# A change to a kernel

A Trainium2 kernel in Tile for eight cores. Each change is traced through the code before it is run; then its result is given, and at the end why.

## The inputs

From the reference program:

~~~python
D_MODEL = 2048
BATCH = 1
SEQ = 256
DEPTH = 1
ATTN_WIDTH = D_MODEL // 2
ATTN_HEAD_DIM = 128
N_ATTN_HEADS = ATTN_WIDTH // ATTN_HEAD_DIM
SSM_WIDTH = D_MODEL - ATTN_WIDTH
SSM_HEAD_DIM = 64
N_SSM_HEADS = SSM_WIDTH // SSM_HEAD_DIM
N_SSM_GROUPS = 2
SSM_HEADS_PER_GROUP = N_SSM_HEADS // N_SSM_GROUPS
D_STATE = 128
SSM_CONV = 4
SSM_CHUNK = 256
SSM_CONV_CH = SSM_WIDTH + 2 * N_SSM_GROUPS * D_STATE
MOBA_BLOCK = 256
MOBA_TOPK = 3
MOBA_Q_CHUNK = 32
REL_BUCKETS = 32
REL_MAX_DIST = 128
FFN_DIM = 5632
FFN_CONV = 3
IN_COLS = 3 * ATTN_WIDTH + 2 * SSM_WIDTH + 2 * N_SSM_GROUPS * D_STATE + N_SSM_HEADS
EPS = 1e-6
kernel_name = 'hymba_moba_ssd_convffn_adaln'
_drawn_inputs = setup_float32
def setup_float32(seed: int = 0) -> dict:
    key = jax.random.key(0)
    ks = jax.random.split(key, 24)
    f32 = jnp.float32
    nrm = lambda k, shape, sc: jax.random.normal(k, shape, f32) * sc
    dt0 = jnp.exp(jax.random.uniform(ks[10], (DEPTH, N_SSM_HEADS), f32)
                  * (math.log(0.1) - math.log(0.001)) + math.log(0.001))
    return {
        'x': nrm(ks[0], (BATCH, SEQ, D_MODEL), 1.0),
        'c': nrm(ks[1], (BATCH, D_MODEL), 1.0),
        'w_ada': nrm(ks[2], (DEPTH, D_MODEL, 6 * D_MODEL), 0.5 * D_MODEL ** -0.5),
        'b_ada': nrm(ks[3], (DEPTH, 6 * D_MODEL), 0.01),
        'norm_mix_g': 1.0 + nrm(ks[4], (DEPTH, D_MODEL), 0.05),
        'w_in': nrm(ks[5], (DEPTH, D_MODEL, IN_COLS), D_MODEL ** -0.5),
        'rel_bias': nrm(ks[6], (REL_BUCKETS, N_ATTN_HEADS), 0.2),
        'attn_norm_g': 1.0 + nrm(ks[7], (DEPTH, ATTN_WIDTH), 0.05),
        'conv_ssm_w': nrm(ks[8], (DEPTH, SSM_CONV, SSM_CONV_CH), SSM_CONV ** -0.5),
        'conv_ssm_b': nrm(ks[9], (DEPTH, SSM_CONV_CH), 0.01),
        'dt_bias': dt0 + jnp.log(-jnp.expm1(-dt0)),
        'a_log': jnp.log(jax.random.uniform(ks[11], (DEPTH, N_SSM_HEADS), f32, 1.0, 16.0)),
        'd_skip': 1.0 + nrm(ks[12], (DEPTH, N_SSM_HEADS), 0.1),
        'ssm_norm_g': 1.0 + nrm(ks[13], (DEPTH, SSM_WIDTH), 0.05),
        'w_out': nrm(ks[14], (DEPTH, ATTN_WIDTH + SSM_WIDTH, D_MODEL), (ATTN_WIDTH + SSM_WIDTH) ** -0.5),
        'norm_ffn_g': 1.0 + nrm(ks[15], (DEPTH, D_MODEL), 0.05),
        'w_up': nrm(ks[16], (DEPTH, D_MODEL, 2 * FFN_DIM), D_MODEL ** -0.5),
        'conv_ffn_w': nrm(ks[17], (DEPTH, FFN_CONV, 2 * FFN_DIM), FFN_CONV ** -0.5),
        'conv_ffn_b': nrm(ks[18], (DEPTH, 2 * FFN_DIM), 0.01),
        'w_down': nrm(ks[19], (DEPTH, FFN_DIM, D_MODEL), FFN_DIM ** -0.5),
        'final_norm_g': 1.0 + nrm(ks[20], (D_MODEL,), 0.05),
    }
def setup_float32(seed=0):
    import zlib
    import numpy as np
    out = dict(_drawn_inputs(seed))
    spreads = {}
    factors = {'b_ada': 3.818,
     'norm_mix_g': 3.261,
     'rel_bias': 2.914,
     'attn_norm_g': 5.412,
     'conv_ssm_b': 21.467,
     'd_skip': 111.785,
     'ssm_norm_g': 4.974,
     'norm_ffn_g': 3.674,
     'conv_ffn_b': 8.0}
    for name, (base, spread) in spreads.items():
        noise = np.random.default_rng([zlib.crc32(name.encode()), seed]).standard_normal(out[name].shape)
        drawn = base * np.exp(spread * noise) if base else spread * noise
        out[name] = __import__('jax').numpy.asarray(drawn.astype(out[name].dtype))
    for name, factor in factors.items():
        out[name] = (out[name] * factor).astype(out[name].dtype)
    return out
def setup_inputs():
    return {k: jnp.asarray(v).astype(jnp.bfloat16) for k, v in setup_float32(0).items()}
~~~

## The kernel

This version passes the check below. Parts that the changes do not touch are left out, as marked.

~~~python
import math
import ml_dtypes
import numpy as np
import concourse.bass as bass
from concourse import mybir
BF = mybir.dt.bfloat16
F32 = mybir.dt.float32
AF = mybir.ActivationFunctionType
OP = mybir.AluOpType
AX = mybir.AxisListType
ET = mybir.EngineType
NEG = -1.0e30
EPS = 1e-6
D = 2048
S = 256
KT = 16
FF = 5632
FS = 704
GROUPS = [list(range(8))]
def input_shard_spec():
    c8 = ("core_a", "core_b", "hbm")
    c4 = ("core_b", "hbm")
# ... lines 23 to 37 left out
    ident = np.eye(128, dtype=np.float32)
    flip = np.ascontiguousarray(ident[::-1])
    ones = np.ones((128, 128), np.float32)
    upper = (i[:, None] <= i[None, :]).astype(np.float32)
    big = np.concatenate([ident, flip, upper, ones, upper], axis=1)
    hot = np.zeros((33, 384), np.float32)
# ... lines 44 to 62 left out
def kernel(tc, ins, outs):
# ... lines 64 to 68 left out
    u_d = nc.dram_tensor("u_scratch", [2, 384], BF)
    x, c = ins["x"], ins["c"]
    w_ada, w_in, w_up = ins["w_ada"], ins["w_in"], ins["w_up"]
    w_out, w_down = ins["w_out"], ins["w_down"]
    pid = nc.partition_id()
    sync_dep = mybir.DependencyInfo(mybir.DependencyClass.Sync, mybir.DependencyReason.DATA)
# ... lines 75 to 78 left out
    ):
        cnt = [0]
        def T(shape, dt=BF, name=None, tag=None, **kw):
            cnt[0] += 1
            nm = name or f"t{cnt[0]}"
            return sb.tile(shape, dt, name=nm, tag=tag or nm, **kw)
        def PS(dt=F32, name=None):
            cnt[0] += 1
            return psp.tile([128, 512 if dt == F32 else 1024], dt, name=name or f"p{cnt[0]}", tag="bank")
        dn = [accp.tile([128, 512], F32, name=f"dn{i}") for i in range(2)]
        def busy(n):
            for _ in range(n):
                nc.tensor.matmul(dn[1][:, 0:512], ident, big[:, 0:512], start=True, stop=True)
        weights = []
        def wload(out, in_, eng=None, depth=3):
            i = (eng or nc.sync).dma_start(out=out, in_=in_)
            if depth and len(weights) >= depth:
                tc.add_manual_dep(i.ins, weights[-depth].ins.name, sync_dep, reason="pace")
            weights.append(i)
            return i
# ... lines 99 to 102 left out
        ident = big[:, 0:128]
        flip = big[:, 128:256]
        upper = big[:, 256:384]
        ones = big[:, 384:512]
# ... lines 107 to 109 left out
        ada = {}
        def load_ada(kind, depth):
            t = T([128, KT, 256], name=f"ada{kind}", tag="ada", bufs=3)
            for h in range(4):
                wload(t[:, 4 * h : 4 * h + 4, :], ada_src[:, 4 * h : 4 * h + 4, kind, bass.ds(pid * 256, 256)], depth=depth)
            ada[kind] = t
        x_sb = T([128, 2, D], name="x_sb", tag="x0")
# ... lines 117 to 126 left out
        nc.scalar.dma_start(out=rows1[14:16, :], in_=ins["norm_ffn_g"][0].rearrange("(i p) -> i p", p=128))
        a = pid // 4
        j4 = pid % 4
        g2 = j4 // 2
        w_in_t = w_in[0].rearrange("(k p) c -> p k c", p=128)
        win = T([128, KT, 768], name="win", tag="A")
        wdt = T([128, KT, 4], name="wdt")
        off = [
            pid * 256 + a * 2048,
            pid * 256 + a * 2048 + 1024,
            nc.s_assert_within((1 - a) * (j4 * 256) + a * (g2 * 128 + 3072) + 2048, 2048, 5248, skip_runtime_bounds_check_because="pid is in range(8)"),
            nc.s_assert_within((1 - a) * (j4 * 256) + a * (g2 * 128 + 3200) + 2176, 2176, 5504, skip_runtime_bounds_check_because="pid is in range(8)"),
        ]
        wid = [256, 256, 128, 128]
        pos = [0, 256, 512, 640]
        nc.gpsimd.dma_start(out=wdt[:], in_=w_in_t[:, :, bass.ds(j4 * 4 + 5632, 4)])
        for s_ in (0, 2, 3, 1):
            nh = wid[s_] // 64
            for h in range(nh):
                kk = KT // nh
                wload(
                    win[:, kk * h : kk * h + kk, pos[s_] : pos[s_] + wid[s_]],
                    w_in_t[:, kk * h : kk * h + kk, bass.ds(off[s_], wid[s_])],
                )
        hot = T([33, 384], name="hot")
        rel = T([33, 2], name="rel")
        nc.gpsimd.memset(rel[:], 1.0)
        nc.gpsimd.dma_start(out=hot[:], in_=hot_d[:, :])
        nc.gpsimd.dma_start(out=rel[0:32, :], in_=ins["rel_bias"][:, :])
        rows2 = T([24, 128], name="rows2")
        cw = ins["conv_ssm_w"][0]
        cb = ins["conv_ssm_b"]
        nc.gpsimd.dma_start(out=rows2[0:8, :], in_=cw[:, bass.ds(j4 * 256, 256)].rearrange("t (i p) -> t i p", p=128))
        nc.gpsimd.dma_start(out=rows2[8:12, :], in_=cw[:, bass.ds(g2 * 128 + 1024, 128)])
        nc.gpsimd.dma_start(out=rows2[12:16, :], in_=cw[:, bass.ds(g2 * 128 + 1280, 128)])
        nc.gpsimd.dma_start(out=rows2[16:18, :], in_=cb[0:1, bass.ds(j4 * 256, 256)].rearrange("o (i p) -> (o i) p", p=128))
        nc.gpsimd.dma_start(out=rows2[18:19, :], in_=cb[0:1, bass.ds(g2 * 128 + 1024, 128)])
        nc.gpsimd.dma_start(out=rows2[19:20, :], in_=cb[0:1, bass.ds(g2 * 128 + 1280, 128)])
        nc.gpsimd.dma_start(out=rows2[20:22, :], in_=ins["attn_norm_g"][0].rearrange("(i p) -> i p", p=128))
        nc.gpsimd.dma_start(out=rows2[22:24, :], in_=ins["ssm_norm_g"][0].rearrange("(i p) -> i p", p=128))
        hv = T([128, 3, 4], name="hv")
        for i, nm in enumerate(("dt_bias", "a_log", "d_skip")):
            nc.gpsimd.dma_start(out=hv[:, i, :], in_=bass.AP(ins[nm], 0, [[0, 128], [1, 4]]))
        xo = T([128, 2, 256], name="xo")
        nc.gpsimd.dma_start(out=xo[:], in_=x[0].rearrange("(i p) d -> p i d", p=128)[:, :, bass.ds(pid * 256, 256)])
        def columns(rows, n, name, dt=F32):
            p = PS(BF)
            nc.tensor.transpose(p[:, 0:n], rows[0:n, :], ident[0:n, 0:n])
            t = T([128, n], dt, name=name)
            nc.vector.tensor_copy(t[:], p[:, 0:n])
            return t
        def mod_dots(kind):
            p = PS()
            for i in range(2):
                for k in range(KT):
                    nc.tensor.matmul(p[:, i : i + 1], ada[kind][:, k, 128 * i : 128 * i + 128], sc[:, k : k + 1], start=(k == 0), stop=(k == KT - 1))
            return p
        def mod_vec(kind):
            p = mod_dots(kind)
            t = T([128, 2], F32, name=f"mod{kind}")
            nc.vector.tensor_tensor(t[:], p[:, 0:2], v1[:, 2 * kind : 2 * kind + 2], op=OP.add)
            return t
        def gather(dst, src, pattern):
            with tc.collective(replica_groups=GROUPS, shared_outs=[dst], sems=1) as cc:
                (recv,) = cc.sems
                inc = cc.remote_dma_broadcast_einops(dst, src, remote_sem=recv, repeat=pattern)
                cc.wait_inc(recv, inc, acquire=[dst])
        def gathers(*triples):
            with tc.collective(replica_groups=GROUPS, shared_outs=[t[0] for t in triples], sems=len(triples)) as cc:
                incs = [cc.remote_dma_broadcast_einops(d, s_, remote_sem=cc.sems[n], repeat=p_) for n, (d, s_, p_) in enumerate(triples)]
                for n, inc in enumerate(incs):
                    cc.wait_inc(cc.sems[n], inc, acquire=[triples[n][0]])
        sc = T([128, 16], name="sc")
        ce = T([128, 16], F32, name="ce")
        gs = T([128, 2, 2], F32, name="gs")
        gsa = T([128, 8, 2, 2], F32, name="gsa")
        junk = T([128, D], name="junk", tag="wo")
        junk2 = T([128, D], name="junk2", tag="ev3")
        ss = T([128, 2], F32, name="ss")
        rs = T([128, 2], F32, name="rs")
        eps_t = T([128, 1], F32, name="eps_t")
        xT = T([128, KT, S], name="xT", tag="H", bufs=2)
        hT = T([128, KT, S], name="hT", tag="H", bufs=2)
        scr = T([128, 8 * 2 * 258], name="scr", tag="E2")
        dg = scr[:, 0:2048].rearrange("p (i c) -> p i c", i=16)
        u_sb = T([2, 384], name="u_sb")
        bias_r = T([128, 2, 256], name="bias_r")
        xoT = T([128, 2, S], name="xoT")
        pad = T([128, 4, 4 + S], name="pad")
        identf = T([128, 128], F32, name="identf")
        with tc.manual_schedule(engines={ET.PE, ET.Activation, ET.DVE, ET.Pool}):
            nc.vector.memset(eps_t[:], EPS)
            nc.gpsimd.memset(pad[:], 0.0)
            nc.gpsimd.tensor_copy(identf[:], ident)
            nc.scalar.preload_act_table_set("natural_log_exp_and_others")
            pc = PS(BF)
            nc.tensor.transpose(pc[:, 0:16], c_sb[:], ident[0:16, 0:16])
            nc.scalar.activation(ce[:], pc[:, 0:16], AF.Exp, scale=-1.0)
            nc.vector.tensor_scalar(ce[:], ce[:], 1.0, None, op0=OP.add)
            nc.vector.reciprocal(ce[:], ce[:])
            nc.vector.tensor_tensor(sc[:], ce[:], pc[:, 0:16], op=OP.mult)
            busy(12)
            nc.scalar.activation(junk[:], x_sb[:, 0, :], AF.Square, accum_out=ss[:, 0:1])
            nc.vector.scalar_tensor_tensor(junk2[:], x_sb[:, 1, :], 1.0, x_sb[:, 1, :], op0=OP.mult, op1=OP.mult, accum_out=ss[:, 1:2])
            nc.scalar.activation(rs[:], ss[:], AF.Ln, bias=eps_t[:], scale=1.0 / D)
            nc.scalar.activation(rs[:], rs[:], AF.Exp, scale=-0.5)
            for i in range(2):
                nc.vector.tensor_scalar(x_sb[:, i, :], x_sb[:, i, :], rs[:, i : i + 1], None, op0=OP.mult)
            v1 = columns(rows1, 16, "v1")
            v2 = columns(rows2, 24, "v2")
            pu = PS()
            nc.tensor.matmul(pu[0:2, 0:384], rel[:], hot[:], start=True, stop=True)
            m1 = mod_vec(1)
            nc.vector.scalar_tensor_tensor(gs[:, 0, :], m1[:], 1.0, v1[:, 12:14], op0=OP.add, op1=OP.mult)
            nc.vector.tensor_copy(u_sb[:], pu[0:2, 0:384])
            def turn_x(q):
                p = PS(BF)
                for kk in range(4):
                    for i in range(2):
                        k = 4 * q + kk
                        nc.tensor.transpose(p[:, 256 * kk + 128 * i : 256 * kk + 128 * i + 128], x_sb[:, i, 128 * k : 128 * k + 128], ident)
                dst = xT[:, 4 * q : 4 * q + 4, :].rearrange("p k t -> p (k t)")
                if q % 2:
                    nc.vector.tensor_copy(dst, p[:])
                else:
                    nc.scalar.copy(dst, p[:])
            for q in range(4):
                turn_x(q)
            p0 = mod_dots(0)
            nc.vector.tensor_tensor(gs[:, 1, :], p0[:, 0:2], v1[:, 0:2], op=OP.add)
            nc.gpsimd.dma_start(out=u_d[:, :], in_=u_sb[:])
            gather(gsa[:], gs[:], "R p a b -> S p R a b")
            pxo = PS(BF)
            for dt_ in range(2):
                for i in range(2):
                    nc.tensor.transpose(pxo[:, 256 * dt_ + 128 * i : 256 * dt_ + 128 * i + 128], xo[:, i, 128 * dt_ : 128 * dt_ + 128], ident)
            nc.vector.tensor_copy(xoT[:].rearrange("p a t -> p (a t)"), pxo[:, 0:512])
            busy(6)
            for k in range(KT):
                s1 = gsa[:, k // 2, 0, k % 2 : k % 2 + 1]
                s2 = gsa[:, k // 2, 1, k % 2 : k % 2 + 1]
                if k % 3 == 2:
                    nc.scalar.activation(hT[:, k, :], xT[:, k, :], AF.Identity, bias=s2, scale=s1)
                else:
                    nc.vector.tensor_scalar(hT[:, k, :], xT[:, k, :], s1, s2, op0=OP.mult, op1=OP.add)
            for i in range(8):
                nc.gpsimd.tensor_scalar(dg[:, i, :], ident, v2[:, i : i + 1], None, op0=OP.mult)
# ... lines 274 to 281 left out
            for g in range(2):
                nc.gpsimd.dma_start(out=rows3[15 * g : 15 * g + 15, :], in_=fw[:, g, bass.ds(pid * FS, 640)].rearrange("t (i p) -> t i p", p=128))
                nc.gpsimd.dma_start(out=rows3[33 + 5 * g : 38 + 5 * g, :], in_=fb[0, g : g + 1, bass.ds(pid * FS, 640)].rearrange("o (i p) -> (o i) p", p=128))
            nc.gpsimd.dma_start(out=rows3[30:33, :].rearrange("t (g c) -> t g c", g=2), in_=fw[:, :, bass.ds(pid * FS + 640, 64)])
            nc.gpsimd.dma_start(out=rows3[43:44, :].rearrange("t (g c) -> t g c", g=2), in_=fb[:, :, bass.ds(pid * FS + 640, 64)])
            fin_g = T([128, 256], name="fin_g")
            nc.gpsimd.dma_start(out=fin_g[:], in_=bass.AP(ins["final_norm_g"], 0, [[0, 128], [1, 256]]))
        load_ada(2, 3)
        wo = T([128, KT, 256], name="wo", tag="wo")
        for h in range(4):
            wload(wo[:, 4 * h : 4 * h + 4, :], w_out[0].rearrange("(k p) c -> p k c", p=128)[:, 4 * h : 4 * h + 4, :])
        load_ada(4, 3)
        load_ada(3, 3)
        wu = T([128, KT, 2, FS], name="wu")
        wu_src = w_up[0].rearrange("(k p) (g c) -> p k g c", p=128, c=FF)
        def load_up(c0, c1):
            for g in range(2):
                for kq in range(4):
                    wload(wu[:, 4 * kq : 4 * kq + 4, g, c0:c1], wu_src[:, 4 * kq : 4 * kq + 4, g, bass.ds(pid * FS + c0, c1 - c0)])
        load_up(0, 256)
        pay1 = [T([128, S], name=f"pay1_{h}") for h in range(2)]
        st1 = T([1, 2, S], name="st1")
        def proj(p, c0, w=128, o0=0):
            for k in range(KT):
                nc.tensor.matmul(p[:, o0 : o0 + S], win[:, k, c0 : c0 + w], hT[:, k, :], start=(k == 0), stop=(k == KT - 1))
        def hilo(dst, p):
            nc.scalar.copy(dst[:, 0, :], p)
            nc.vector.tensor_tensor(dst[:, 1, :], p, dst[:, 0, :], op=OP.subtract)
        def attn_arm():
            qk = T([128, 4, S], name="qk")
            v_sb = T([128, 2, 256], name="v_sb")
            sq = T([128, 2, S], name="sqa")
            mx = T([128, 4], F32, name="mx")
            sm = T([128, 4], F32, name="sm")
            prs = [T([128, 384], name=f"pr{h}") for h in range(2)]
            pTs = [T([128, 384], name=f"pT{h}") for h in range(2)]
            spans = ((0, 256), (256, 384))
            def qk_proj(m):
                p = PS()
                proj(p, 128 * m)
                if m < 2:
                    nc.scalar.activation(qk[:, m, :], p[:, 0:S], AF.Identity, scale=128.0**-0.5)
                else:
                    nc.vector.tensor_copy(qk[:, m, :], p[:, 0:S])
            def logits(h):
                ps_ = PS()
                nc.tensor.matmul(ps_[:, 0:256], flip, bias_r[:, h, :], start=True, stop=False)
                nc.tensor.matmul(ps_[:, 0:256], qk[:, h, 128:256], qk[:, 2 + h, :], start=False, stop=True)
                nc.tensor.matmul(ps_[:, 256:384], flip, bias_r[:, h, 128:256], start=True, stop=False)
                nc.tensor.matmul(ps_[:, 256:384], qk[:, h, 0:128], qk[:, 2 + h, 0:128], start=False, stop=True)
                for i, (lo, hi) in enumerate(spans):
                    n = 2 * h + i
                    nc.vector.tensor_reduce(mx[:, n : n + 1], ps_[:, lo:hi], axis=AX.X, op=OP.max, negate=True)
                    nc.scalar.activation(prs[h][:, lo:hi], ps_[:, lo:hi], AF.Exp, bias=mx[:, n : n + 1], accum_out=sm[:, n : n + 1])
            def norm(h):
                nc.vector.reciprocal(sm[:, 2 * h : 2 * h + 2], sm[:, 2 * h : 2 * h + 2])
                for i, (lo, hi) in enumerate(spans):
                    nc.vector.tensor_scalar(prs[h][:, lo:hi], prs[h][:, lo:hi], sm[:, 2 * h + i : 2 * h + i + 1], None, op0=OP.mult)
            def vproj(i):
                p = PS()
                for k in range(KT):
                    nc.tensor.matmul(p[:, 0:256], hT[:, k, 128 * i : 128 * i + 128], win[:, k, 512:768], start=(k == 0), stop=(k == KT - 1))
                nc.scalar.copy(v_sb[:, i, :], p[:, 0:256])
            def turn(h):
                pt = PS(BF)
                nc.tensor.transpose(pt[:, 0:128], prs[h][:, 256:384], ident)
                nc.tensor.transpose(pt[:, 128:256], prs[h][:, 0:128], ident)
                nc.tensor.transpose(pt[:, 256:384], prs[h][:, 128:256], ident)
                nc.vector.tensor_copy(pTs[h][:], pt[:, 0:384])
            def pv(h):
                po = PS()
                nc.tensor.matmul(po[:, 0:256], v_sb[:, 0, 128 * h : 128 * h + 128], pTs[h][:, 0:256], start=True, stop=False)
                nc.tensor.matmul(po[:, 128:256], v_sb[:, 1, 128 * h : 128 * h + 128], pTs[h][:, 256:384], start=False, stop=True)
                nc.scalar.activation(sq[:, h, :], po[:, 0:256], AF.Square)
                nc.vector.tensor_scalar(pay1[h][:], po[:, 0:256], v2[:, 20 + h : 21 + h], None, op0=OP.mult)
                nc.tensor.matmul(pstat[0:1, 0:256], ones[:, 0:1], sq[:, h, :], start=(h == 0), stop=(h == 1))
            qk_proj(0)
            qk_proj(1)
            vproj(0)
            vproj(1)
            qk_proj(2)
            logits(0)
            qk_proj(3)
            logits(1)
            norm(0)
            pstat = PS()
            turn(0)
            norm(1)
            pv(0)
            turn(1)
            pv(1)
            hilo(st1, pstat[0:1, 0:256])
            busy(20)
        def ssm_arm():
            pd = PS()
            for i in range(2):
                for k in range(KT):
                    nc.tensor.matmul(pd[:, 4 * i : 4 * i + 4], hT[:, k, 128 * i : 128 * i + 128], wdt[:, k, :], start=(k == 0), stop=(k == KT - 1))
            dsk = T([128, 2], F32, name="dsk")
            ea = T([128, 4], F32, name="ea")
            nc.scalar.activation(ea[:], hv[:, 1, :], AF.Exp)
            vd = T([128, 2, 4], F32, name="vd")
            va = T([128, 2, 4], F32, name="va")
# ... lines 385 to 388 left out
            xbc = T([128, 4, S], name="xbc")
            def conv_in(m, c0):
                p = PS()
                proj(p, c0)
                nc.vector.tensor_copy(pad[:, m, 4 : 4 + S], p[:, 0:S])
            def conv(m):
                p2 = PS()
                for t in range(4):
                    nc.tensor.matmul(p2[:, 0:S], dg[:, (2 * t + m if m < 2 else 4 * m + t), :], pad[:, m, 1 + t : 1 + t + S], start=(t == 0), stop=(t == 3))
                nc.scalar.activation(xbc[:, m, :], p2[:, 0:S], AF.Silu, bias=v2[:, 16 + m : 17 + m])
# ... lines 399 to 425 left out
            for h in range(4):
# ... lines 427 to 433 left out
                L = T([128, 384], name=f"L{h}")
# ... lines 435 to 442 left out
            X = T([128, 2, 4, 64], name="X")
# ... lines 444 to 446 left out
            def zproj(m):
                p = PS()
                proj(p, 256 + 128 * m)
                nc.scalar.activation(zs[:, m, :], p[:, 0:S], AF.Silu)
            def tokens(m):
                px = PS(BF)
                for i in range(2):
                    nc.tensor.transpose(px[:, 128 * i : 128 * i + 128], xbc[:, m, 128 * i : 128 * i + 128], ident)
                nc.vector.tensor_tensor(
                    X[:, :, 2 * m : 2 * m + 2, :], px[:, 0:256].rearrange("p (i h d) -> p i h d", i=2, h=2),
                    dtv[:, :, 2 * m : 2 * m + 2].unsqueeze(3).to_broadcast([128, 2, 2, 64]), op=OP.mult,
                )
            def mix(m):
                py = PS()
                for hh in range(2):
                    h = 2 * m + hh
                    o = py[64 * hh : 64 * hh + 64, :]
                    nc.tensor.matmul(o[:, 0:256], X[:, 0, h, :], Lt[h][:, 0:256], start=True, stop=False)
                    nc.tensor.matmul(o[:, 128:256], X[:, 1, h, :], Lt[h][:, 256:384], start=False, stop=True)
                nc.vector.scalar_tensor_tensor(ys[m][:], xbc[:, m, :], dsk[:, m : m + 1], py[:, 0:256], op0=OP.mult, op1=OP.add)
            def finish(m):
                nc.vector.tensor_tensor(ys[m][:], ys[m][:], zs[:, m, :], op=OP.mult)
                nc.scalar.activation(sq[:, m, :], ys[m][:], AF.Square)
                nc.vector.tensor_scalar(pay1[m][:], ys[m][:], v2[:, 22 + m : 23 + m], None, op0=OP.mult)
            def stat(m):
                nc.tensor.matmul(pstat[0:1, 0:256], ones[:, 0:1], sq[:, m, :], start=(m == 0), stop=(m == 1))
# ... lines 473 to 476 left out
            pg = PS()
            nc.tensor.matmul(pg[:, 0:256], xbc[:, 2, 0:128], xbc[:, 3, :], start=True, stop=True)
            nc.tensor.matmul(pg[:, 256:384], xbc[:, 2, 128:256], xbc[:, 3, 128:256], start=True, stop=True)
            G = T([128, 384], name="G")
            nc.vector.tensor_tensor(G[:], pg[:, 0:384], gmask, op=OP.mult)
            for h in range(4):
                nc.vector.tensor_tensor(Lt[h][:], Lt[h][:], G[:], op=OP.mult)
            zproj(1)
            mix(0)
            mix(1)
            finish(0)
            finish(1)
            stat(0)
            stat(1)
            hilo(st1, pstat[0:1, 0:256])
            nc.scalar.preload_act_table_set("natural_log_exp_and_others")
        with tc.manual_schedule(engines={ET.PE, ET.Activation, ET.DVE}):
            for arm in tc.Switch({e: a for e in (ET.PE, ET.Activation, ET.DVE)}, 2):
                if arm == 0:
                    attn_arm()
                else:
                    ssm_arm()
        ev1 = [T([128, 8, S], name=f"ev1_{h}", tag=f"x{h}") for h in range(2)]
        sv1 = T([8, 2, S], name="sv1")
        gathers(
            (ev1[0][:], pay1[0][:], "R p t -> S p R t"),
            (ev1[1][:], pay1[1][:], "R p t -> S p R t"),
            (sv1[:], st1[:], "R p a t -> S (R p) a t"),
        )
        mid = tc.manual_schedule(engines={ET.PE, ET.Activation, ET.DVE})
        mid.__enter__()
        gate_m = mod_vec(2)
        load_ada(5, 3)
        load_up(256, 512)
        load_up(512, 704)
        wd = T([128, 8, 6, 256], name="wd", tag="A")
        wd_src = w_down[0].rearrange("(r f) c -> r f c", r=8)
        for r in range(8):
            wload(wd[:, r, 0:5, :], wd_src[r, 0:640, :].rearrange("(i p) c -> p i c", p=128))
        wload(wd[0:64, :, 5, :], wd_src[:, 640:704, :].rearrange("r p c -> p r c"))
        scale_f = mod_vec(4)
        shift_f = mod_vec(3)
        gsf = T([128, 2], F32, name="gsf")
        nc.vector.scalar_tensor_tensor(gsf[:], scale_f[:], 1.0, v1[:, 14:16], op0=OP.add, op1=OP.mult)
        R1 = T([128, 3, S], F32, name="R1")
        def sum_stat(p, n, sv):
            for q_ in range(2):
                nc.tensor.matmul(p, sel[:, 128 * n : 128 * n + 128], sv[:, q_, :], start=(q_ == 0), stop=(q_ == 1))
        def rstd(dst, p):
            nc.scalar.activation(dst, p, AF.Ln, bias=eps_t[:])
            nc.scalar.activation(dst, dst, AF.Exp, scale=-0.5)
        x1 = T([128, 2, S], F32, name="x1")
        pay2 = [T([128, 258], name=f"pay2_{i}") for i in range(2)]
        st2 = T([1, 2, S], name="st2")
        sq2 = T([128, 2, S], name="sq2")
        for i in range(2):
            nc.vector.tensor_copy(pay2[i][:, 256:258], shift_f[:, i : i + 1].to_broadcast([128, 2]))
        v3 = columns(rows3, 44, "v3")
        def tap(t, idx):
            j = 15 * (idx // 5) + 5 * t + idx % 5 if idx < 10 else 30 + t
            return v3[:, j : j + 1]
        wsum = T([128, 11], F32, name="wsum")
        for g0, st_ in ((0, 0), (5, 15)):
            nc.vector.tensor_tensor(wsum[:, g0 : g0 + 5], v3[:, st_ : st_ + 5], v3[:, st_ + 5 : st_ + 10], op=OP.add)
            nc.vector.tensor_tensor(wsum[:, g0 : g0 + 5], wsum[:, g0 : g0 + 5], v3[:, st_ + 10 : st_ + 15], op=OP.add)
        nc.vector.tensor_tensor(wsum[:, 10:11], v3[:, 30:31], v3[:, 31:32], op=OP.add)
        nc.vector.tensor_tensor(wsum[:, 10:11], wsum[:, 10:11], v3[:, 32:33], op=OP.add)
        busy(4)
        for i in range(2):
            acc = T([128, S], F32, name=f"mixacc{i}", tag="mixacc")
            tmp = T([128, S], F32, name=f"mixtmp{i}", tag="mixtmp")
            for n, (r0, r1) in enumerate(((4, 6), (6, 8), (0, 4))):
                pp = PS()
                ks = [(r, h) for h in range(2) for r in range(r0, r1)]
                for q_, (r, h) in enumerate(ks):
                    nc.tensor.matmul(pp[:, 0:S], wo[:, 2 * r + h, 128 * i : 128 * i + 128], ev1[h][:, r, :], start=(q_ == 0), stop=(q_ == len(ks) - 1))
                if i == 0 and n == 0:
                    pr1 = PS()
                    sum_stat(pr1[:, 0:256], 1, sv1)
                    sum_stat(pr1[:, 256:512], 2, sv1)
                    rstd(R1[:, 0:2, :].rearrange("p n t -> p (n t)"), pr1[:, 0:512])
                    pr0 = PS()
                    sum_stat(pr0[:, 0:256], 0, sv1)
                    rstd(R1[:, 2, :], pr0[:, 0:256])
                nc.vector.scalar_tensor_tensor(tmp[:], pp[:, 0:S], gate_m[:, i : i + 1], R1[:, n, :], op0=OP.mult, op1=OP.mult)
                nc.vector.tensor_tensor((x1[:, i, :] if n == 2 else acc[:]), tmp[:], (xoT[:, i, :] if n == 0 else acc[:]), op=OP.add)
            nc.vector.tensor_scalar(pay2[i][:, 0:S], x1[:, i, :], gsf[:, i : i + 1], None, op0=OP.mult)
            nc.scalar.activation(sq2[:, i, :], x1[:, i, :], AF.Square)
        gate_f = mod_vec(5)
        pst2 = PS()
        for i in range(2):
            nc.tensor.matmul(pst2[0:1, 0:S], ones[:, 0:1], sq2[:, i, :], start=(i == 0), stop=(i == 1))
        hilo(st2, pst2[0:1, 0:S])
        gfb = T([128, 256], F32, name="gfb", tag="zs")
        pgf = PS()
        for i in range(2):
            gd = T([128, 128], name=f"gd{i}")
            nc.vector.tensor_scalar(gd[:], ident, gate_f[:, i : i + 1], None, op0=OP.mult)
            nc.tensor.matmul(pgf[:, 128 * i : 128 * i + 128], ones, gd[:], start=True, stop=True)
        nc.vector.tensor_copy(gfb[:], pgf[:, 0:256])
        x1t = T([128, 2, 256], F32, name="x1t", tag="xbc")
        for tt in range(2):
            px1 = PS()
            for i in range(2):
                nc.tensor.transpose(px1[:, 128 * i : 128 * i + 128], x1[:, i, 128 * tt : 128 * tt + 128], identf[:])
            nc.scalar.copy(x1t[:, tt, :], px1[:, 0:256])
        busy(5)
        ev2 = [T([128, 8, 258], name=f"ev2_{i}", tag=f"E{2 + i}") for i in range(2)]
        sv2 = T([8, 2, S], name="sv2")
        gathers(
            (ev2[0][:], pay2[0][:], "R p t -> S p R t"),
            (ev2[1][:], pay2[1][:], "R p t -> S p R t"),
            (sv2[:], st2[:], "R p a t -> S (R p) a t"),
        )
        mid.__exit__(None, None, None)
        Rf = T([128, S], F32, name="Rf")
        wm = T([128, KT, 2, 64], name="wm")
        def up_tile(n, idx):
            p = PS()
            for q_ in range(KT):
                h, r = q_ // 8, q_ % 8
                k = 2 * r + h
                if idx < 5:
                    lhs = wu[:, k, 0, 128 * idx : 128 * idx + 128]
                elif idx < 10:
                    lhs = wu[:, k, 1, 128 * (idx - 5) : 128 * (idx - 5) + 128]
                else:
                    lhs = wm[:, k, :, :].rearrange("p g c -> p (g c)")
                nc.tensor.matmul(p[:, 0:257], lhs, ev2[h][:, r, 0:257], start=(q_ == 0), stop=(q_ == KT - 1))
            if n == 0:
                prf = PS()
                sum_stat(prf[:, 0:256], 3, sv2)
                rstd(Rf[:], prf[:, 0:256])
                tc.keep_in_program_order(nc.scalar.preload_act_table(AF.Silu))
            u = T([128, 4 + S], name=f"u{n}", tag="u", bufs=4)
            nc.vector.tensor_scalar(u[:, 2:4], p[:, 256:257].to_broadcast([128, 2]), -1.0, None, op0=OP.mult)
            bia = T([128, 1], F32, name=f"bia{n}", tag="bia", bufs=4)
            nc.vector.scalar_tensor_tensor(bia[:], p[:, 256:257], wsum[:, idx : idx + 1], v3[:, 33 + idx : 34 + idx], op0=OP.mult, op1=OP.add)
            nc.vector.tensor_tensor(u[:, 4 : 4 + S], p[:, 0:S], Rf[:], op=OP.mult)
            o = T([128, S], name=f"cv{n}", tag="cv", bufs=4)
            if n < 10:
                nc.scalar.activation(o[:], u[:, 4 : 4 + S], AF.Identity, bias=bia[:], scale=tap(2, idx))
            else:
                nc.vector.tensor_scalar(o[:], u[:, 4 : 4 + S], tap(2, idx), bia[:], op0=OP.mult, op1=OP.add)
            nc.vector.scalar_tensor_tensor(o[:], u[:, 3 : 3 + S], tap(1, idx), o[:], op0=OP.mult, op1=OP.add)
            nc.vector.scalar_tensor_tensor(o[:], u[:, 2 : 2 + S], tap(0, idx), o[:], op0=OP.mult, op1=OP.add)
            return o
        evs = {}
        n_up = 0
        for j_, i in enumerate((0, 1, 2, 3, 5, 4)):
            at = T([128, S], name=f"at{i}", tag=f"L{i}" if i < 4 else None)
            sg = T([128, S], name=f"sg{i}", tag="sg", bufs=2)
            if j_ % 2 == 0:
                evp = T([128, 2, 8, S], name=f"ev3_{j_}", tag="H" if j_ < 4 else "ev3", bufs=2 if j_ < 4 else 1)
            ev = evp[:, j_ % 2]
            if j_ == 2:
                for g in range(2):
                    nc.scalar.copy(wm[:, :, g, :], wu[:, :, g, 640:704])
            if i < 5:
                og = up_tile(n_up, i)
                ov = up_tile(n_up + 1, 5 + i)
                n_up += 2
                nc.scalar.activation(sg[:], og[:], AF.Silu)
                nc.vector.tensor_tensor(at[:], sg[:], ov[:], op=OP.mult)
                np_ = 128
            else:
                om = up_tile(n_up, 10)
                n_up += 1
# ... lines 645 to 652 left out
        order = (0, 1, 2, 3, 5, 4)
        def down(tt, tiles):
            for i in tiles:
                ev, np_ = evs[i]
                for r in range(8):
                    nc.tensor.matmul(
                        dn[tt][:, 0:256], ev[0:np_, r, 128 * tt : 128 * tt + 128], wd[0:np_, r, i, :],
                        start=(i == 0 and r == 0), stop=(i == order[-1] and r == 7),
                    )
        with tc.manual_schedule(engines={ET.PE}):
# ... lines 663 to 665 left out
            down(1, order[2:])
        ot = T([128, 2, 8, 256], name="ot", tag="wo")
        for tt in range(2):
            pay4 = T([128, 256], name=f"pay4_{tt}")
            ev4 = T([128, 8, 256], name=f"ev4_{tt}", tag=f"x{tt}")
            st4 = T([128, 8], F32, name=f"st4_{tt}")
            stat4 = T([128, 1], F32, name=f"stat4_{tt}")
            jk = T([128, 256], name=f"jk{tt}")
            x2 = T([128, 256], F32, name=f"x2_{tt}", tag=f"y{tt}")
            nc.vector.tensor_tensor(x2[:], dn[tt][:, 0:256], gfb[:], op=OP.mult)
            nc.vector.tensor_tensor(x2[:], x2[:], x1t[:, tt, :], op=OP.add)
            nc.scalar.activation(jk[:], x2[:], AF.Square, accum_out=stat4[:])
            nc.vector.tensor_tensor(pay4[:], x2[:], fin_g[:], op=OP.mult)
            gathers((ev4[:], pay4[:], "R p t -> S p R t"), (st4[:], stat4[:], "R p a -> S p (R a)"))
            sf = T([128, 1], F32, name=f"sf{tt}")
            nc.vector.tensor_reduce(sf[:], st4[:], axis=AX.X, op=OP.add)
            nc.scalar.activation(sf[:], sf[:], AF.Ln, bias=eps_t[:], scale=1.0 / D)
            nc.scalar.activation(sf[:], sf[:], AF.Exp, scale=-0.5)
            o = ot[:, tt]
            nc.vector.tensor_scalar(o[:, 0:6, :], ev4[:, 0:6, :], sf[:], None, op0=OP.mult)
            nc.scalar.activation(o[:, 6:8, :], ev4[:, 6:8, :], AF.Identity, scale=sf[:])
            nc.sync.dma_start(out=outs[0][0, 128 * tt : 128 * tt + 128, :], in_=o.rearrange("p r d -> p (r d)"))
~~~

## The check

Each version is built for the chip and then run in the instruction-level simulator with its race detector on. The run must end, and the outputs must be finite and agree with the reference within bounds. A version can fail by a data race, a semaphore race, a deadlock, NaN or inf, wrong values, a read of memory that it has not written, or a refusal by the build. The simulator fills memory that was never written with NaN and refuses most reads of bytes that still belong to an earlier tile. Tile gives a tile its slot at its first write; tiles of one tag take their slots in the order in which the code first writes them, while other ready work may be reordered; a deadlock over slots is found when the kernel is built.

## Change 1, to the kernel above

~~~diff
--- before.py
+++ after.py
@@ -140,14 +140,17 @@
         wid = [256, 256, 128, 128]
         pos = [0, 256, 512, 640]
         nc.gpsimd.dma_start(out=wdt[:], in_=w_in_t[:, :, bass.ds(j4 * 4 + 5632, 4)])
-        for s_ in (0, 2, 3, 1):
-            nh = wid[s_] // 64
+        def load_win(s_, after=None):
+            nh = 4
+            kk = KT // nh
             for h in range(nh):
-                kk = KT // nh
-                wload(
+                i = wload(
                     win[:, kk * h : kk * h + kk, pos[s_] : pos[s_] + wid[s_]],
                     w_in_t[:, kk * h : kk * h + kk, bass.ds(off[s_], wid[s_])],
                 )
+                if after is not None and h == 0:
+                    tc.add_manual_dep(i.ins, after.ins.name, sync_dep, reason="leave the DMA queues to the exchange")
+        load_win(0)
         hot = T([33, 384], name="hot")
         rel = T([33, 2], name="rel")
         nc.gpsimd.memset(rel[:], 1.0)
@@ -201,7 +204,6 @@
         gs = T([128, 2, 2], F32, name="gs")
         gsa = T([128, 8, 2, 2], F32, name="gsa")
         junk = T([128, D], name="junk", tag="wo")
-        junk2 = T([128, D], name="junk2", tag="ev3")
         ss = T([128, 2], F32, name="ss")
         rs = T([128, 2], F32, name="rs")
         eps_t = T([128, 1], F32, name="eps_t")
@@ -226,19 +228,14 @@
             nc.vector.reciprocal(ce[:], ce[:])
             nc.vector.tensor_tensor(sc[:], ce[:], pc[:, 0:16], op=OP.mult)
             busy(12)
-            nc.scalar.activation(junk[:], x_sb[:, 0, :], AF.Square, accum_out=ss[:, 0:1])
-            nc.vector.scalar_tensor_tensor(junk2[:], x_sb[:, 1, :], 1.0, x_sb[:, 1, :], op0=OP.mult, op1=OP.mult, accum_out=ss[:, 1:2])
-            nc.scalar.activation(rs[:], ss[:], AF.Ln, bias=eps_t[:], scale=1.0 / D)
-            nc.scalar.activation(rs[:], rs[:], AF.Exp, scale=-0.5)
             for i in range(2):
+                nc.scalar.activation(junk[:], x_sb[:, i, :], AF.Square, accum_out=ss[:, i : i + 1])
+                nc.scalar.activation(rs[:, i : i + 1], ss[:, i : i + 1], AF.Ln, bias=eps_t[:], scale=1.0 / D)
+                nc.scalar.activation(rs[:, i : i + 1], rs[:, i : i + 1], AF.Exp, scale=-0.5)
                 nc.vector.tensor_scalar(x_sb[:, i, :], x_sb[:, i, :], rs[:, i : i + 1], None, op0=OP.mult)
             v1 = columns(rows1, 16, "v1")
-            v2 = columns(rows2, 24, "v2")
-            pu = PS()
-            nc.tensor.matmul(pu[0:2, 0:384], rel[:], hot[:], start=True, stop=True)
             m1 = mod_vec(1)
             nc.vector.scalar_tensor_tensor(gs[:, 0, :], m1[:], 1.0, v1[:, 12:14], op0=OP.add, op1=OP.mult)
-            nc.vector.tensor_copy(u_sb[:], pu[0:2, 0:384])
             def turn_x(q):
                 p = PS(BF)
                 for kk in range(4):
@@ -253,9 +250,16 @@
             for q in range(4):
                 turn_x(q)
             p0 = mod_dots(0)
-            nc.vector.tensor_tensor(gs[:, 1, :], p0[:, 0:2], v1[:, 0:2], op=OP.add)
+            gs_done = nc.vector.tensor_tensor(gs[:, 1, :], p0[:, 0:2], v1[:, 0:2], op=OP.add)
+            load_win(2, gs_done)
+            load_win(3)
+            load_win(1)
+            v2 = columns(rows2, 24, "v2")
+            pu = PS()
+            nc.tensor.matmul(pu[0:2, 0:384], rel[:], hot[:], start=True, stop=True)
+            nc.vector.tensor_copy(u_sb[:], pu[0:2, 0:384])
+            gather(gsa[:], gs[:], "R p a b -> S p R a b")
             nc.gpsimd.dma_start(out=u_d[:, :], in_=u_sb[:])
-            gather(gsa[:], gs[:], "R p a b -> S p R a b")
             pxo = PS(BF)
             for dt_ in range(2):
                 for i in range(2):
@@ -294,11 +298,12 @@
         load_ada(3, 3)
         wu = T([128, KT, 2, FS], name="wu")
         wu_src = w_up[0].rearrange("(k p) (g c) -> p k g c", p=128, c=FF)
-        def load_up(c0, c1):
+        def load_up(c0, c1, after=None, first=0):
             for g in range(2):
                 for kq in range(4):
-                    wload(wu[:, 4 * kq : 4 * kq + 4, g, c0:c1], wu_src[:, 4 * kq : 4 * kq + 4, g, bass.ds(pid * FS + c0, c1 - c0)])
-        load_up(0, 256)
+                    i = wload(wu[:, 4 * kq : 4 * kq + 4, g, c0:c1], wu_src[:, 4 * kq : 4 * kq + 4, g, bass.ds(pid * FS + c0, c1 - c0)])
+                    if after is not None and 4 * g + kq == first:
+                        tc.add_manual_dep(i.ins, after.ins.name, sync_dep, reason="leave the DMA queues to the exchange")
         pay1 = [T([128, S], name=f"pay1_{h}") for h in range(2)]
         st1 = T([1, 2, S], name="st1")
         def proj(p, c0, w=128, o0=0):
@@ -307,6 +312,9 @@
         def hilo(dst, p):
             nc.scalar.copy(dst[:, 0, :], p)
             nc.vector.tensor_tensor(dst[:, 1, :], p, dst[:, 0, :], op=OP.subtract)
+        mods = {k: T([128, 2], F32, name=f"mod{k}") for k in (2, 3, 4)}
+        def mod_add(kind, p):
+            nc.vector.tensor_tensor(mods[kind][:], p[:, 0:2], v1[:, 2 * kind : 2 * kind + 2], op=OP.add)
         def attn_arm():
             qk = T([128, 4, S], name="qk")
             v_sb = T([128, 2, 256], name="v_sb")
@@ -364,14 +372,17 @@
             qk_proj(3)
             logits(1)
             norm(0)
+            norm(1)
+            mod_add(2, mod_dots(2))
+            mod_add(4, mod_dots(4))
             pstat = PS()
             turn(0)
-            norm(1)
+            turn(1)
             pv(0)
-            turn(1)
             pv(1)
             hilo(st1, pstat[0:1, 0:256])
-            busy(20)
+            mod_add(3, mod_dots(3))
+            busy(8)
         def ssm_arm():
             pd = PS()
             for i in range(2):
@@ -486,9 +497,15 @@
             mix(1)
             finish(0)
             finish(1)
+            p2_ = mod_dots(2)
+            p4_ = mod_dots(4)
             stat(0)
             stat(1)
             hilo(st1, pstat[0:1, 0:256])
+            p3_ = mod_dots(3)
+            mod_add(2, p2_)
+            mod_add(4, p4_)
+            mod_add(3, p3_)
             nc.scalar.preload_act_table_set("natural_log_exp_and_others")
         with tc.manual_schedule(engines={ET.PE, ET.Activation, ET.DVE}):
             for arm in tc.Switch({e: a for e in (ET.PE, ET.Activation, ET.DVE)}, 2):
@@ -505,20 +522,13 @@
         )
         mid = tc.manual_schedule(engines={ET.PE, ET.Activation, ET.DVE})
         mid.__enter__()
-        gate_m = mod_vec(2)
-        load_ada(5, 3)
-        load_up(256, 512)
-        load_up(512, 704)
-        wd = T([128, 8, 6, 256], name="wd", tag="A")
-        wd_src = w_down[0].rearrange("(r f) c -> r f c", r=8)
-        for r in range(8):
-            wload(wd[:, r, 0:5, :], wd_src[r, 0:640, :].rearrange("(i p) c -> p i c", p=128))
-        wload(wd[0:64, :, 5, :], wd_src[:, 640:704, :].rearrange("r p c -> p r c"))
-        scale_f = mod_vec(4)
-        shift_f = mod_vec(3)
+        gate_m, scale_f, shift_f = mods[2], mods[4], mods[3]
         gsf = T([128, 2], F32, name="gsf")
-        nc.vector.scalar_tensor_tensor(gsf[:], scale_f[:], 1.0, v1[:, 14:16], op0=OP.add, op1=OP.mult)
-        R1 = T([128, 3, S], F32, name="R1")
+        arm_done = nc.vector.scalar_tensor_tensor(gsf[:], scale_f[:], 1.0, v1[:, 14:16], op0=OP.add, op1=OP.mult)
+        load_up(0, 256, arm_done, 2)
+        xog = T([128, 2, S], F32, name="xog")
+        for i in range(2):
+            nc.vector.tensor_scalar(xog[:, i, :], xoT[:, i, :], gsf[:, i : i + 1], None, op0=OP.mult)
         def sum_stat(p, n, sv):
             for q_ in range(2):
                 nc.tensor.matmul(p, sel[:, 128 * n : 128 * n + 128], sv[:, q_, :], start=(q_ == 0), stop=(q_ == 1))
@@ -541,46 +551,65 @@
             nc.vector.tensor_tensor(wsum[:, g0 : g0 + 5], wsum[:, g0 : g0 + 5], v3[:, st_ + 10 : st_ + 15], op=OP.add)
         nc.vector.tensor_tensor(wsum[:, 10:11], v3[:, 30:31], v3[:, 31:32], op=OP.add)
         nc.vector.tensor_tensor(wsum[:, 10:11], wsum[:, 10:11], v3[:, 32:33], op=OP.add)
-        busy(4)
+        busy(6)
+        lnv = T([128, 3, S], F32, name="lnv")
+        ratio = T([128, 2, S], name="ratio")
+        R0 = T([128, S], F32, name="R0")
+        pp = [PS() for i in range(2)]
+        def out_mm(r0, r1, i, first, last):
+            ks = [(r, h) for h in range(2) for r in range(r0, r1)]
+            for q_, (r, h) in enumerate(ks):
+                nc.tensor.matmul(
+                    pp[i][:, 0:S], wo[:, 2 * r + h, 128 * i : 128 * i + 128], ev1[h][:, r, :],
+                    start=(first and q_ == 0), stop=(last and q_ == len(ks) - 1),
+                )
+        out_mm(0, 4, 0, True, False)
+        pr0 = PS()
+        sum_stat(pr0[:, 0:256], 0, sv1)
+        pr1 = PS()
+        for g in range(2):
+            sum_stat(pr1[:, 256 * g : 256 * g + 256], 1 + g, sv1)
+        nc.scalar.activation(lnv[:, 2, :], pr0[:, 0:256], AF.Ln, bias=eps_t[:])
+        for g in range(2):
+            nc.scalar.activation(lnv[:, g, :], pr1[:, 256 * g : 256 * g + 256], AF.Ln, bias=eps_t[:])
+            nc.vector.tensor_tensor(lnv[:, g, :], lnv[:, g, :], lnv[:, 2, :], op=OP.subtract)
+        for g in range(2):
+            nc.scalar.activation(ratio[:, g, :], lnv[:, g, :], AF.Exp, scale=-0.5)
+        nc.scalar.activation(R0[:], lnv[:, 2, :], AF.Exp, scale=-0.5)
+        out_mm(0, 4, 1, True, False)
+        for g in range(2):
+            for h in range(2):
+                for r in range(4 + 2 * g, 6 + 2 * g):
+                    nc.vector.tensor_tensor(ev1[h][:, r, :], ev1[h][:, r, :], ratio[:, g, :], op=OP.mult)
+            for i in range(2):
+                out_mm(4 + 2 * g, 6 + 2 * g, i, False, g == 1)
+        tm = T([128, 2, S], F32, name="tm")
         for i in range(2):
-            acc = T([128, S], F32, name=f"mixacc{i}", tag="mixacc")
-            tmp = T([128, S], F32, name=f"mixtmp{i}", tag="mixtmp")
-            for n, (r0, r1) in enumerate(((4, 6), (6, 8), (0, 4))):
-                pp = PS()
-                ks = [(r, h) for h in range(2) for r in range(r0, r1)]
-                for q_, (r, h) in enumerate(ks):
-                    nc.tensor.matmul(pp[:, 0:S], wo[:, 2 * r + h, 128 * i : 128 * i + 128], ev1[h][:, r, :], start=(q_ == 0), stop=(q_ == len(ks) - 1))
-                if i == 0 and n == 0:
-                    pr1 = PS()
-                    sum_stat(pr1[:, 0:256], 1, sv1)
-                    sum_stat(pr1[:, 256:512], 2, sv1)
-                    rstd(R1[:, 0:2, :].rearrange("p n t -> p (n t)"), pr1[:, 0:512])
-                    pr0 = PS()
-                    sum_stat(pr0[:, 0:256], 0, sv1)
-                    rstd(R1[:, 2, :], pr0[:, 0:256])
-                nc.vector.scalar_tensor_tensor(tmp[:], pp[:, 0:S], gate_m[:, i : i + 1], R1[:, n, :], op0=OP.mult, op1=OP.mult)
-                nc.vector.tensor_tensor((x1[:, i, :] if n == 2 else acc[:]), tmp[:], (xoT[:, i, :] if n == 0 else acc[:]), op=OP.add)
-            nc.vector.tensor_scalar(pay2[i][:, 0:S], x1[:, i, :], gsf[:, i : i + 1], None, op0=OP.mult)
+            nc.vector.scalar_tensor_tensor(tm[:, i, :], pp[i][:, 0:S], gate_m[:, i : i + 1], R0[:], op0=OP.mult, op1=OP.mult)
+            pay2_done = nc.vector.scalar_tensor_tensor(pay2[i][:, 0:S], tm[:, i, :], gsf[:, i : i + 1], xog[:, i, :], op0=OP.mult, op1=OP.add)
+        for i in range(2):
+            nc.vector.tensor_tensor(x1[:, i, :], tm[:, i, :], xoT[:, i, :], op=OP.add)
             nc.scalar.activation(sq2[:, i, :], x1[:, i, :], AF.Square)
-        gate_f = mod_vec(5)
+        load_up(256, 512, pay2_done)
+        load_up(512, 704)
+        load_ada(5, 3)
+        wd = T([128, 8, 6, 256], name="wd", tag="A")
+        wd_src = w_down[0].rearrange("(r f) c -> f r c", r=8)
+        for i in (0, 1, 2, 3, 5, 4):
+            w_ = 128 if i < 5 else 64
+            for rh in range(2):
+                wload(wd[0:w_, 4 * rh : 4 * rh + 4, i, :], wd_src[128 * i : 128 * i + w_, 4 * rh : 4 * rh + 4, :])
         pst2 = PS()
         for i in range(2):
             nc.tensor.matmul(pst2[0:1, 0:S], ones[:, 0:1], sq2[:, i, :], start=(i == 0), stop=(i == 1))
         hilo(st2, pst2[0:1, 0:S])
-        gfb = T([128, 256], F32, name="gfb", tag="zs")
-        pgf = PS()
-        for i in range(2):
-            gd = T([128, 128], name=f"gd{i}")
-            nc.vector.tensor_scalar(gd[:], ident, gate_f[:, i : i + 1], None, op0=OP.mult)
-            nc.tensor.matmul(pgf[:, 128 * i : 128 * i + 128], ones, gd[:], start=True, stop=True)
-        nc.vector.tensor_copy(gfb[:], pgf[:, 0:256])
         x1t = T([128, 2, 256], F32, name="x1t", tag="xbc")
         for tt in range(2):
             px1 = PS()
             for i in range(2):
                 nc.tensor.transpose(px1[:, 128 * i : 128 * i + 128], x1[:, i, 128 * tt : 128 * tt + 128], identf[:])
             nc.scalar.copy(x1t[:, tt, :], px1[:, 0:256])
-        busy(5)
+        busy(6)
         ev2 = [T([128, 8, 258], name=f"ev2_{i}", tag=f"E{2 + i}") for i in range(2)]
         sv2 = T([8, 2, S], name="sv2")
         gathers(
@@ -629,9 +658,25 @@
             if j_ % 2 == 0:
                 evp = T([128, 2, 8, S], name=f"ev3_{j_}", tag="H" if j_ < 4 else "ev3", bufs=2 if j_ < 4 else 1)
             ev = evp[:, j_ % 2]
+            if j_ == 5:
+                p5 = mod_dots(5)
+                gate_f = T([128, 2], F32, name="gate_f")
+                tc.keep_in_program_order(nc.vector.tensor_tensor(gate_f[:], p5[:, 0:2], v1[:, 10:12], op=OP.add))
+                gfb = T([128, 256], F32, name="gfb", tag="zs")
+                gfb2 = T([128, 256], F32, name="gfb2")
+                x1tf = T([128, 2, 256], F32, name="x1tf")
+                pgf = PS()
+                for g in range(2):
+                    gd = T([128, 128], name=f"gd{g}")
+                    nc.vector.tensor_scalar(gd[:], ident, gate_f[:, g : g + 1], None, op0=OP.mult)
+                    nc.tensor.matmul(pgf[:, 128 * g : 128 * g + 128], ones, gd[:], start=True, stop=True)
+                nc.scalar.copy(gfb[:], pgf[:, 0:256])
+                nc.gpsimd.tensor_tensor(gfb2[:], gfb[:], fin_g[:], op=OP.mult)
+                for tt in range(2):
+                    nc.gpsimd.tensor_tensor(x1tf[:, tt, :], x1t[:, tt, :], fin_g[:], op=OP.mult)
             if j_ == 2:
                 for g in range(2):
-                    nc.scalar.copy(wm[:, :, g, :], wu[:, :, g, 640:704])
+                    tc.keep_in_program_order(nc.scalar.copy(wm[:, :, g, :], wu[:, :, g, 640:704]))
             if i < 5:
                 og = up_tile(n_up, i)
                 ov = up_tile(n_up + 1, 5 + i)
@@ -672,10 +717,12 @@
             stat4 = T([128, 1], F32, name=f"stat4_{tt}")
             jk = T([128, 256], name=f"jk{tt}")
             x2 = T([128, 256], F32, name=f"x2_{tt}", tag=f"y{tt}")
+            x2g = T([128, 256], F32, name=f"x2g_{tt}", tag="mixtmp")
+            nc.vector.tensor_tensor(x2g[:], dn[tt][:, 0:256], gfb2[:], op=OP.mult)
             nc.vector.tensor_tensor(x2[:], dn[tt][:, 0:256], gfb[:], op=OP.mult)
+            nc.vector.tensor_tensor(pay4[:], x2g[:], x1tf[:, tt, :], op=OP.add)
             nc.vector.tensor_tensor(x2[:], x2[:], x1t[:, tt, :], op=OP.add)
             nc.scalar.activation(jk[:], x2[:], AF.Square, accum_out=stat4[:])
-            nc.vector.tensor_tensor(pay4[:], x2[:], fin_g[:], op=OP.mult)
             gathers((ev4[:], pay4[:], "R p t -> S p R t"), (st4[:], stat4[:], "R p a -> S p (R a)"))
             sf = T([128, 1], F32, name=f"sf{tt}")
             nc.vector.tensor_reduce(sf[:], st4[:], axis=AX.X, op=OP.add)
~~~

### Trace

1. The hunks in order.
 - `load_win`: the `win` loads (tag "A") become four per section; sections 2, 3 and 1 move later, and the first load of section 2 carries a manual dependency.
 - `junk2` goes; tag "ev3" keeps its other tile. Both squares write `junk` on ScalarE, with per-column `ss` and `rs`.
 - `columns(rows2...)`, `pu` and `u_sb` move behind `gs`; the gather now precedes the `u_d` store.
 - `load_up` gets `after` and `first`; `mods` for kinds 2, 3, 4 are filled inside the arms.
 - Mixing: `xog`, `lnv`, `ratio`, `R0`, `tm` are new; `R1` and `mixacc` go. `pp` becomes two long accumulation banks, and `ev1` is scaled in place.
 - `wd` is loaded per i; `load_ada(5, 3)` moves later.
 - Up loop: `p5`, `gate_f`, `gfb`, `gfb2`, `x1tf` at `j_ == 5`. Tail: `x2g` with tag "mixtmp".

2. `load_win`. With nh = 4 and kk = 4, the k slices are 0:4, 4:8, 8:12, 12:16 for each of four sections, and `pos` covers 0:768. All are traced before the arms read `win`. Can the wait on `gs_done` close a cycle? `gs_done` needs `p0`, `v1` and the `ada[0]` weights. None needs `win`, and the dependency points backwards in trace order. The initial ada loads are in left-out lines, so their exact queue place is not shown.

3. First norm. Trip 0: ScalarE writes `ss[:, 0:1]`, then `rs[:, 0:1]` through Ln and Exp, and VectorE scales `x_sb[:, 0]`. Trip 1 does the same for column 1. Tile tracks the second write of `junk`. `v2` is first used by `dg`, after its new place. `u_sb` is written before the `u_d` store; the later `bias_r` load is left out.

4. Arms. Both write `mods[2]`, `mods[4]` and `mods[3]`, each reading VectorE's PSUM operand plus `v1` in SBUF, a legal pair. Tag "ada" has three slots. Kind 4 and kind 3 need two earlier slots, released by `mod_vec(1)` and `mod_dots(0)`, both before the arms. Kind 5 needs one freed by an arm's dots. In the SSM arm `p2_`, `p4_`, `pstat` and `p3_` are four banks held together; beside the two `dn` banks this leaves two of eight. The bank pool's count is in a left-out line. VectorE's `hilo` needs only `pstat`, so the late `mod_add` calls create no circular wait.

5. `load_up(0, 256, arm_done, 2)`: `4 * g + kq == 2` is the third of eight loads. `arm_done` needs `mods` and `v1` only, so no `wu` load stands before it in the data chain. `pay2_done` holds the second instruction, i = 1, and guards load 0 of the next range. It needs `wo` and `ev1`, neither loaded behind that wait.

6. Mixing algebra. `lnv[:, g]` becomes ln(v_g) − ln(v_0), and Exp with scale −0.5 gives rstd_g / rstd_0. For g = 0 the rows are r = 4, 5; for g = 1 they are 6, 7, with statistics 1 and 2, as in the removed loop. `R0` multiplies the whole sum, so each term regains its own rstd. `pay2` is tm·gsf + xoT·gsf, and `x1` is tm + xoT: equal to the removed form.

7. Is `pp[0]` damaged while open? Its first matmul starts the bank; g = 0 continues with both flags false, and g = 1 stops at its last k. `pr0`, `pr1` and `pp[1]` are other tiles, hence other banks. The Trainium skill's PSUM page says a start clears bits only in its own 2 KiB bank and quadrants, so the partial sums survive. In `pr1` the two halves run one after the other, the first closed before the second starts. The in-place `ev1` writes touch rows 4 to 7, after the gather's acquire and before their matmuls.

8. `wd`. The view is f, r, c. For i = 0 rows 0:128 go in, i = 2 takes 256:384, and i = 5 takes 640:704 into 64 partitions. The later read `wd[0:np_, r, i, :]` is covered.

9. Late gate. `p5` at `j_ == 5` reads the kind 5 slot; `v1[:, 10:12]` is 2·5. `gfb` leaves PSUM by ScalarE, and GpSimd sees SBUF only. The tail gives dn·gfb·fin + x1t·fin, the removed product distributed. `x2g_1` waits for `x2g_0` to be read by `pay4`; nothing loops.

10. Space, since the tile set grows. Added bytes per partition: `xog` 2048, `lnv` 3072, `ratio` 1024, `R0` 1024, `tm` 2048, `gfb2` 1024, `x1tf` 2048: 12288. Removed: `R1` 3072 and `mixacc` 1024. "mixtmp" survives. Net +8192.

11. Is there room? Large tags: A 24576, ada 24576, x0 8192, x1 4096, H 16384, ev3 8192, E2 8256, E3 4128, wo 8192, `wu` 45056, `wm` 4096: 155744.
 - Constants, rows, vectors, `hot`, `xo`, `u_sb`, `bias_r`, `xoT`, `pad`, `identf`, `fin_g`, `pay1`, `st1`: about 13088.
 - Attention arm: `qk` 2048, `v_sb` 1024, `sq` 1024, `prs` 1536, `pTs` 1536, statistics 64: 7232.
 - SSM arm, printed or fixed by a later tag user: xbc 2048, L 3072, X 1024, G 768, zs 1024, y 2048, small 128: 10112.
 - - Middle: 14496, of which xog, lnv, ratio, R0 and tm are 9216.
 - Up loop: `Rf` 1024, `u` 2176, `bia` 128, `cv` 2048, `sg` 1024, two `at` 1024, `gfb2` 1024, `x1tf` 2048, `gd` 512, `gate_f` 32: 11040.
 - Tail: mixtmp 1024, `pay4` 1024, `jk` 1024, small 192: 3264.
 Sum: 155744 + 59232 = 214976.

12. The Trainium skill's SBUF page gives 224 KiB active less 16 KiB of descriptor scratch, so 212992 bytes. The printed tiles after the change pass that by about 2,000 bytes, before `sel` and the left-out SSM tiles. The earlier total by the same count is 206784, below it. Tags hold separate slots, so disjoint lifetimes under different tags do not save space.

13. Weighing. Values, orders and banks close on the printed lines. The space total does not: the slots outgrow the usable partition, and the builder would meet this before any run. The doubt is whether the full 16 KiB is reserved here, and what the left-out SSM lines hold. The forecast is a build refusal for lack of SBUF space; should the space suffice, the riskiest new access is the in-place `ev1` scaling, closed by the acquire and the tracked reads in `out_mm`.

Verdict before the run: the build refuses it (chance of passing: 47 in 100).

### Result

The version was refused by the build.

~~~text
ValueError: Not enough space for pool "sb" with 215.59375 kb per partition, max_allocated=0 in MemoryType.SB. There was 207.8740234375 kb per partition left
Pool allocated at kernel.py:89
~~~

## Trying a fix

Steps 10 to 12 found it: pool "sb" needs 215.59375 kb where 207.8740234375 kb are left, about 7905 bytes too many, against the change's net 8192. A repair must drop that much; tag "ev3", 8192 bytes, idles from `junk2`'s removal until `j_ == 4`.

~~~diff
--- before.py
+++ after.py
@@ -527,5 +527,6 @@
         arm_done = nc.vector.scalar_tensor_tensor(gsf[:], scale_f[:], 1.0, v1[:, 14:16], op0=OP.add, op1=OP.mult)
         load_up(0, 256, arm_done, 2)
-        xog = T([128, 2, S], F32, name="xog")
+        mixf = T([128, 8, S], F32, name="mixf", tag="ev3")
+        xog = mixf[:, 0:2, :]
         for i in range(2):
             nc.vector.tensor_scalar(xog[:, i, :], xoT[:, i, :], gsf[:, i : i + 1], None, op0=OP.mult)
@@ -553,7 +554,7 @@
         nc.vector.tensor_tensor(wsum[:, 10:11], wsum[:, 10:11], v3[:, 32:33], op=OP.add)
         busy(6)
-        lnv = T([128, 3, S], F32, name="lnv")
+        lnv = mixf[:, 2:5, :]
         ratio = T([128, 2, S], name="ratio")
-        R0 = T([128, S], F32, name="R0")
+        R0 = mixf[:, 5, :]
         pp = [PS() for i in range(2)]
         def out_mm(r0, r1, i, first, last):
@@ -576,5 +577,5 @@
         for g in range(2):
             nc.scalar.activation(ratio[:, g, :], lnv[:, g, :], AF.Exp, scale=-0.5)
-        nc.scalar.activation(R0[:], lnv[:, 2, :], AF.Exp, scale=-0.5)
+        nc.scalar.activation(R0, lnv[:, 2, :], AF.Exp, scale=-0.5)
         out_mm(0, 4, 1, True, False)
         for g in range(2):
@@ -584,7 +585,7 @@
             for i in range(2):
                 out_mm(4 + 2 * g, 6 + 2 * g, i, False, g == 1)
-        tm = T([128, 2, S], F32, name="tm")
+        tm = mixf[:, 6:8, :]
         for i in range(2):
-            nc.vector.scalar_tensor_tensor(tm[:, i, :], pp[i][:, 0:S], gate_m[:, i : i + 1], R0[:], op0=OP.mult, op1=OP.mult)
+            nc.vector.scalar_tensor_tensor(tm[:, i, :], pp[i][:, 0:S], gate_m[:, i : i + 1], R0, op0=OP.mult, op1=OP.mult)
             pay2_done = nc.vector.scalar_tensor_tensor(pay2[i][:, 0:S], tm[:, i, :], gsf[:, i : i + 1], xog[:, i, :], op0=OP.mult, op1=OP.add)
         for i in range(2):
~~~

`xog` 2048, `lnv` 3072, `R0` 1024 and `tm` 2048 bytes fill `mixf` exactly, so the pool falls by 8192 bytes to 207.59375 kb, under the limit by about 287 bytes. The four views are disjoint. `ev3_4` now waits for the last read of `tm`, which does not need `ev3_4`, so no slot cycle arises. What remains is a fault that the refusal hid, in the moved loads or the late gate. Chance of passing: 82 in 100.

The patched version passed the check.

The run confirms that the pool fits again and that no second fault shows in the check; the patched version was not run on a chip. The patch cures the overflow. It gives up nothing of the change except separate lifetimes: the four tiles now share one slot, which is released only after the last read of `tm`. `sq2`, 1024 bytes, could likewise reuse the dead "sqa" slot. No total was printed for the patched version.

## Why change 1 failed

A tag keeps its own slots for the whole pool, however short its tiles live. This comes from Tile's pool and from `tag=tag or nm` in `T`, which makes the name the tag where none is given. The limit comes from the message.

Before the change nothing but a narrow margin protected these lines: by the reported total less the net 8192, the passing kernel stood at 212576 bytes, with 287 to spare, so even one more 1024-byte tile under a new tag would have been refused.

On a chip. The build refuses this version, so no program exists and nothing reaches a chip.

The trace in hindsight. The forecast was right. Steps 10 to 12 decided it: the net growth of 8192 and the printed sum of 214976 both recount correctly. The build's total is 5792 bytes higher, which leaves room for left-out tiles such as `sel`, set aside openly in the trace. The limit of 212992 follows the Trainium skill's SBUF page; the build had 129 bytes less.

Step 4 is false in one phrase, "needs only `pstat`": the subtract in `hilo` also reads `dst[:, 0, :]`, written by `nc.scalar.copy`. No fault follows from it.

Steps 2 and 3, and the bank count in step 4, touch left-out lines. The refusal settles step 13's doubt about the reserve but says nothing on values, order or PSUM banks. The patched version passed with those parts of the change in place.

To carry over. When a change gives several intermediates new names in a pool where each name is its own tag, add up every tag's largest tile times its bufs and compare the total with the space left; without `offset=`, finished tiles under other tags give nothing back unless the new tiles take those tags.
